# A change to a kernel

A Trainium2 kernel in raw Bass. Each change is traced through the code before it is run; then its result is given, and at the end why.

## The inputs

From the reference program:

~~~python
D_MODEL = 1024
BATCH = 1
SEQ = 256
DEPTH = 1
CHUNK = 64
MIX_WIDTH = D_MODEL
ATT_WIDTH = D_MODEL // 2
HD = 64
N_Q = ATT_WIDTH // HD
N_KV = 2
GROUP = N_Q // N_KV
ML_WIDTH = MIX_WIDTH - ATT_WIDTH
ML_H = 4
ML_D = ML_WIDTH // ML_H
CONV_W = 4
ROPE_THETA = 10000.0
ATT_Q_W = N_Q * HD
ATT_KV_W = N_KV * HD
IN_SIZES = (ATT_Q_W, ATT_KV_W, ATT_KV_W, ML_WIDTH, ML_WIDTH, ML_WIDTH, ML_WIDTH, ML_H, ML_H)
IN_WIDTH = ATT_Q_W + 2 * ATT_KV_W + 4 * ML_WIDTH + 2 * ML_H
N_MEM = 256
MEM_HEADS = 4
MEM_HD = D_MODEL // MEM_HEADS
N_EXPERTS = 32
TOP_K = 4
D_FF = D_MODEL
SWIGLU_LIMIT = 7.0
SWIGLU_ALPHA = 1.702
MOE_BLOCK = 256
DEEPNORM_ALPHA = (2.0 * DEPTH) ** 0.25
DEEPNORM_BETA = (8.0 * DEPTH) ** -0.25
LN_EPS = 1e-5
kernel_name = 'hybrid_swa_mlstm_moe_encoder_layer'
_drawn_inputs = setup_inputs
def setup_inputs(seed: int = 0) -> dict:
    key = jax.random.key(seed)
    ks = iter(jax.random.split(key, 32))
    nrm = lambda shape: jax.random.normal(next(ks), shape, jnp.float32)
    L = DEPTH
    beta = DEEPNORM_BETA
    col_scale = np.concatenate([
        np.ones(ATT_Q_W + ATT_KV_W), np.full(ATT_KV_W, beta),
        np.ones(2 * ML_WIDTH), np.full(ML_WIDTH, beta), np.ones(ML_WIDTH + 2 * ML_H)]).astype(np.float32)
    return {
        'x': nrm((BATCH, SEQ, D_MODEL)),
        'mem': nrm((BATCH, N_MEM, D_MODEL)),
        'w_in': nrm((L, D_MODEL, IN_WIDTH)) * (D_MODEL ** -0.5) * jnp.asarray(col_scale),
        'conv_w': nrm((L, CONV_W, 2 * ML_WIDTH)) * (CONV_W ** -0.5),
        'conv_b': 0.02 * nrm((L, 2 * ML_WIDTH)),
        'attn_sinks': 0.5 * nrm((L, N_Q)),
        'b_igate': 0.1 * nrm((L, ML_H)),
        'b_fgate': jnp.linspace(3.0, 6.0, ML_H)[None, :] + 0.1 * nrm((L, ML_H)),
        'mlstm_norm_w': 1.0 + 0.02 * nrm((L, ML_WIDTH)),
        'w_out': nrm((L, MIX_WIDTH, D_MODEL)) * (MIX_WIDTH ** -0.5) * beta,
        'ln1_g': 1.0 + 0.02 * nrm((L, D_MODEL)),
        'ln1_b': 0.02 * nrm((L, D_MODEL)),
        'w_cq': nrm((L, D_MODEL, D_MODEL)) * (D_MODEL ** -0.5),
        'w_ck': nrm((L, D_MODEL, D_MODEL)) * (D_MODEL ** -0.5),
        'w_cv': nrm((L, D_MODEL, D_MODEL)) * (D_MODEL ** -0.5) * beta,
        'w_co': nrm((L, D_MODEL, D_MODEL)) * (D_MODEL ** -0.5) * beta,
        'ln2_g': 1.0 + 0.02 * nrm((L, D_MODEL)),
        'ln2_b': 0.02 * nrm((L, D_MODEL)),
        'w_router': nrm((L, D_MODEL, N_EXPERTS)) * (D_MODEL ** -0.5),
        'b_router': 0.01 * nrm((L, N_EXPERTS)),
        'w_gu': nrm((L, N_EXPERTS, D_MODEL, 2 * D_FF)) * (D_MODEL ** -0.5) * beta,
        'b_gu': 0.02 * nrm((L, N_EXPERTS, 2 * D_FF)),
        'w_down': nrm((L, N_EXPERTS, D_FF, D_MODEL)) * (D_FF ** -0.5) * beta,
        'b_down': 0.02 * nrm((L, N_EXPERTS, D_MODEL)),
        'ln3_g': 1.0 + 0.02 * nrm((L, D_MODEL)),
        'ln3_b': 0.02 * nrm((L, D_MODEL)),
    }
def setup_inputs(seed=0):
    import zlib
    import numpy as np
    out = dict(_drawn_inputs(seed))
    spreads = {}
    factors = {'conv_b': 8.0,
     'attn_sinks': 56.068,
     'b_igate': 64.0,
     'mlstm_norm_w': 23.522,
     'b_router': 7.414,
     'b_gu': 8.0,
     'b_down': 6.277,
     'ln3_g': 8.03,
     'ln3_b': 7.986}
    for name, (base, spread) in spreads.items():
        noise = np.random.default_rng([zlib.crc32(name.encode()), seed]).standard_normal(out[name].shape)
        drawn = base * np.exp(spread * noise) if base else spread * noise
        out[name] = __import__('jax').numpy.asarray(drawn.astype(out[name].dtype))
    for name, factor in factors.items():
        out[name] = (out[name] * factor).astype(out[name].dtype)
    return out
~~~

## The kernel

This version passes the check below. Parts that the changes do not touch are left out, as marked.

~~~python
from contextlib import ExitStack
import concourse.bass as bass
from concourse import mybir
F32 = mybir.dt.float32
BF16 = mybir.dt.bfloat16
I32 = mybir.dt.int32
U32 = mybir.dt.uint32
ALU = mybir.AluOpType
ACT = mybir.ActivationFunctionType
AX_X = mybir.AxisListType.X
P = 128
D = 1024
SEQ = 256
TT = SEQ // P
KT = D // P
CHUNK = 64
NCHUNK = SEQ // CHUNK
HD = 64
# ... lines 19 to 27 left out
N_EXP = 32
TOP_K = 4
# ... lines 30 to 32 left out
DEEPNORM_ALPHA = 2.0 ** 0.25
# ... lines 34 to 41 left out
SLOTS = 32
GROUPS = P // SLOTS
Q = D // GROUPS
MAX_PASSES = N_EXP + (SEQ * TOP_K) // (SLOTS + 1) + 2
# ... lines 46 to 48 left out
SLOT = 4096
# ... lines 50 to 57 left out
UNIT_SLOT = [6, 4, 0, 8, 10, 2]
# ... lines 59 to 65 stand in the diff
def front_slot(piece):
    n = PIECES.index(piece)
    return n % FRONT_SLOTS, n // FRONT_SLOTS + (n % FRONT_SLOTS > 0)
def layer_program(nc, x, memT, x_kv, w_mq, w_in, conv_p, early, early_par, late, w_out, ln_p, ln2_cols, w_cq, w_ck, w_cv, w_co,
                  w_router, b_router, w_gu, b_gu, w_down, b_down, out):
    with ExitStack() as ctx:
        def sb(name, shape, dt=F32):
            return ctx.enter_context(nc.sbuf_tensor(name, shape, dt))
        def sem(name):
            return ctx.enter_context(nc.semaphore(name))
        ring = sb("ring", [P, RING * SLOT])
        res = sb("res", [P, TT, D])
# ... lines 78 to 86 stand in the diff
            return ring[:, i * SLOT:(i + 1) * SLOT]
# ... lines 88 to 97 left out
        tT = S11[:, 0:half].rearrange("p (k t) -> p k t", k=KT)
        lnp = S11[:, half:SLOT]
# ... lines 100 to 127 left out
        sinks, bgate, normw = (early_c[:, E_PAR:E_PAR + 8], early_c[:, E_PAR + 8:E_PAR + 16],
# ... lines 129 to 134 stand in the diff
        bdown3 = route_c[:, 0:4 * P].bitcast(BF16)
        iota = late_c[:, L_IOTA:L_IOTA + SLOTS]
        key_row = late_c[:, L_KEYROW:L_KEYROW + N_EXP]
        rank_at = late_c[:, L_RANK:L_RANK + N_EXP]
# ... lines 139 to 179 left out
        xg = wk[:, 0:256].rearrange("p (b g s) -> p b g s", b=2, g=GROUPS)
        xg_second = sm[:, 0:256].rearrange("p (b g s) -> p b g s", b=2, g=GROUPS)
# ... lines 182 to 189 left out
        sgm = wk[:, 1664:1664 + Q]
        actT = wk[:, 1920:1920 + 2 * P].rearrange("p (b g s) -> p b g s", b=2, g=GROUPS)
        bdown_parts = wk[:, 1152:1152 + D // 2].bitcast(BF16)
# ... lines 193 to 199 stand in the diff
        onehot = wk[:, 2176:2432].rearrange("p (j e) -> p j e", j=8)
# ... lines 201 to 203 left out
        own_count, keys, beaten, placed, pos_row, earlier, npass_row, npass_own = (wk[:, 512 + 32 * i:544 + 32 * i] for i in range(8))
# ... lines 205 to 213 left out
        first, last = wk[:, 2960:2961], wk[:, 2961:2962]
# ... lines 215 to 218 left out
        logits = wk[:, 3296:3360].rearrange("p (t e) -> p t e", t=TT)
        top8 = wk[:, 3104:3120].rearrange("p (t k) -> p t k", t=TT)
        idx8 = wk[:, 3120:3136].bitcast(U32).rearrange("p (t k) -> p t k", t=TT)
        eg = wk[:, 3144:3152].rearrange("p (t k) -> p t k", t=TT)
        rmax = wk[:, 3152:3154]
# ... lines 224 to 227 left out
        selm = wk[:, 3232:3296].rearrange("p (t e) -> p t e", t=TT)
# ... lines 229 to 244 left out
        asum = sm[:, 188:204].rearrange("p (t h) -> p t h", t=TT)
        asnk = sm[:, 204:220].rearrange("p (t h) -> p t h", t=TT)
        lst = sm[:, 220:244].rearrange("p (t c s) -> p t c s", t=TT, c=2)
        lag = sm[:, 244:248].rearrange("p (t s) -> p t s", t=TT)
# ... lines 249 to 259 stand in the diff
        sums_ready, third_ready, values_ready = sem("sums_ready"), sem("third_ready"), sem("values_ready")
# ... lines 261 to 267 left out
        router_landed, bdown_landed = sem("router_landed"), sem("bdown_landed")
        ln_landed = [sem(f"ln{i}_landed") for i in range(1, 4)]
# ... lines 270 to 281 left out
        var_ready, lnlog_ready, normed = sem("var_ready"), sem("lnlog_ready"), sem("normed")
# ... lines 283 to 285 left out
        rmax_ready, rexp_ready, sel_ready, rank_ready = sem("rmax_ready"), sem("rexp_ready"), sem("sel_ready"), sem("rank_ready")
        tables_ready = sem("tables_ready")
# ... lines 288 to 297 stand in the diff
        gcl_ready, sgm_ready, act_ready = sem("gcl_ready"), sem("sgm_ready"), sem("act_ready")
        scT_done, scT_ready, aT_done, aT_ready = sem("scT_done"), sem("scT_ready"), sem("aT_done"), sem("aT_ready")
        y_ready, scattered = sem("y_ready"), sem("scattered")
        xrows_ready, xgT_done = sem("xrows_ready"), sem("xgT_done")
# ... lines 302 to 305 left out
        weighted, spread_ready, scale_ready, shifted = sem("weighted"), sem("spread_ready"), sem("scale_ready"), sem("shifted")
        def columns(w, c0, n):
# ... lines 308 to 318 left out
        UNITS = ["akav", "mq", "mk", "aq", "ck0", "ck1", "cvA", "hmT", "pv",
# ... lines 320 to 323 left out
        taken = {u: pair_taken[i % 2] for i, u in enumerate(UNITS)}
        TAKEN_BEFORE = {u: sum(TAKES[w] for w in UNITS[i % 2:i:2]) for i, u in enumerate(UNITS)}
        def unit_banks(u):
            p_ = PAIR_COUNT[u][0]
            return psum[2 * p_], psum[2 * p_ + 1]
        def wait_unit(eng, u):
            eng.wait_ge(pair_ready[PAIR_COUNT[u][0]], PAIR_COUNT[u][1])
        def wait_piece_used(eng, piece):
# ... lines 332 to 343 left out
            else:
# ... lines 345 to 350 stand in the diff
            for i in range(HEAD):
                kk = slice(HEAD_K * i, HEAD_K * i + HEAD_K)
                sp.dma_start(head[:, kk, :], x_kv[:, kk, :]).then_inc(head_landed[i], 16)
            def load_piece(n, piece):
# ... lines 355 to 358 left out
                sp.dma_start(slot_view(s, width), columns(w, c0, width)).then_inc(slot_landed[s], 16)
# ... lines 360 to 373 left out
            def load_unit(e, u, i):
# ... lines 375 to 380 stand in the diff
                e, c = FILL_ORDER[n]
                s = chunk_slot(e, c)
                if n < RING:
# ... lines 384 to 391 left out
                    elif s == 10:
# ... lines 393 to 400 stand in the diff
                src = w_gu[bass.ds(e, 1), i].rearrange("o p n -> (o p) n") if i < 2 else w_down[bass.ds(e, 1)].rearrange("o p n -> (o p) n")
# ... lines 402 to 447 left out
            sp.dma_start(ln3p, ln_p[2:3].to_broadcast([P, 2 * D])).then_inc(ln_landed[2], 16)
            sp.wait_ge(last_ready, 1)
            sp.dma_start(out[P:2 * P, 0:512], res[:, 1, 0:512]).then_inc(stored, 16)
# ... lines 451 to 453 left out
            sp.dma_start(out[P:2 * P, 512:D], res[:, 1, 512:D]).then_inc(stored, 16)
            sp.wait_ge(final_ready, 2)
            sp.dma_start(out[0:P, 512:D], normal_rows[:, 512:D]).then_inc(stored, 16)
            sp.wait_ge(stored, 32 * TT)
        @block.gpsimd
        def _(pool):
            steps_done = [0]
            def link(ins):
                steps_done[0] += 1
                ins.then_inc(pool_step, 1)
                pool.wait_ge(pool_step, steps_done[0])
            nc.gpsimd.memset(ones, 1.0).then_inc(zero_done, 1)
            nc.gpsimd.memset(av[0:CHUNK, 0, :], 0.0)
            nc.gpsimd.memset(akT[:, 0:CHUNK], 0.0)
            nc.gpsimd.memset(epsc, LN_EPS)
            nc.gpsimd.memset(mv1[:, :, :, P:P + 1], 1.0)
            nc.gpsimd.memset(bgu_raw, 0.0).then_inc(zero_done, 1)
            pool.wait_ge(bgu_landed, 48)
            pool.wait_ge(parts_ready, 1)
# ... lines 473 to 488 left out
            nc.gpsimd.memset(lnm, 0.0).then_inc(bdown_split, 1)
# ... lines 490 to 513 left out
            link(tt(values[1][0], values[1][1], stage4, add))
# ... lines 515 to 524 stand in the diff
        def _(pe):
            mm = nc.tensor.matmul
            def open_unit(u):
                i = UNITS.index(u)
                if i > 1:
                    wait_taken(pe, UNITS[i - 2])
                return unit_banks(u)
            def close_unit(u, ins):
                ins.then_inc(pair_ready[PAIR_COUNT[u][0]], 1)
# ... lines 534 to 562 left out
            for k in range(KT):
# ... lines 564 to 566 left out
                for t in range(TT):
                    ins = mm(b1[:, VG * t:VG * t + VG], xk[:, k, t * P:(t + 1) * P], w[:, k, P:KV_W], start=k == 0 and t == 0, stop=k == KT - 1,
                             skip_group_check=True)
# ... lines 570 to 747 left out
            pe.wait_ge(router_scaled, 1)
# ... lines 749 to 776 left out
            def transpose_half(t, i, bank):
                for k in range(4 * i, 4 * i + 4):
                    ins = nc.tensor.transpose(bank[:, (k % 4) * P:(k % 4) * P + P], res[:, t, k * P:(k + 1) * P], ident)
# ... lines 780 to 791 stand in the diff
# ... lines 792 to 804 left out
            close_unit("x2T0", transpose_half(0, 1, b[1]))
            pe.wait_ge(co_sums, 4)
            last_product(Y, by_k(attended[1][1]), co_t4)
# ... lines 808 to 827 stand in the diff
            mm(psum[4][:, 32:64], strict, selm[:, 1, :], start=False, stop=True).then_inc(rank_ready, 1)
            for t in range(TT):
                ins = mm(psum[7][:, 32:64], ones, selm[:, t, :], start=t == 0, stop=t == 1)
# ... lines 831 to 833 left out
            def strip(bank, g):
# ... lines 835 to 843 stand in the diff
                ins.then_inc(gath_done, 1)
            def transpose_gathered():
                for b in range(2):
                    ins = nc.tensor.transpose(psum[5][:, b * P:(b + 1) * P], xrows.rearrange("p (q b) -> p b q", b=2)[:, b, :], ident)
                ins.then_inc(xgT_done, 1)
            def scatter(end=False):
                for t in range(TT):
                    for d in range(2):
                        r = slice(64 * d, 64 * d + 64)
                        ins = mm(psum[2 * t + d][:], scatT[r, t * P:(t + 1) * P], ysb[r, :], start=False, stop=end,
                                 skip_group_check=True)
# ... lines 855 to 858 left out
            wait_taken(pe, "logit")
# ... lines 860 to 867 left out
            def gate_and_up(bank, rows, words, c):
                w = words.rearrange("p (j n) -> p j n", j=2)
                for kk in range(2):
                    for g in range(GROUPS):
                        ins = mm(hidden(bank, g), rows[:, kk, c, :], half_columns(w[:, kk, :], g), start=False, stop=2 * c + kk == KT - 1,
                                 skip_group_check=True)
# ... lines 874 to 1033 left out
            with pe.Fori(heavy_turn + 1, LOOPS - 1) as it:
                for u in range(UNROLL):
# ... lines 1036 to 1041 stand in the diff
                all_passes(LOOPS - 1, u, ending=u == UNROLL - 1)
            total = pe.snap(passes, min_val=1, max_val=MAX_PASSES)
            pe.wait_ge(y_ready, total + 1)
            pe.wait_ge(scT_ready, total + 1)
            scatter(end=True)
            shifts = ln3p[:, D:2 * D]
            pe.wait_ge(ln_landed[2], 16)
# ... lines 1049 to 1055 stand in the diff
        @block.scalar
        def _(act_e):
            steps_done = [0]
            af = nc.scalar.activation
            def link(ins):
                steps_done[0] += 1
                ins.then_inc(act_step, 1)
                act_e.wait_ge(act_step, steps_done[0])
            act_e.dma_start(convp[:], conv_p).then_inc(conv_landed, 16)
            act_e.wait_ge(head_landed[HEAD - 1], 16)
            act_e.dma_start(early_c[:, E_PAR:E_W], early_par.rearrange("(o n) -> o n", o=1).to_broadcast([P, E_W - E_PAR])).then_inc(par_landed, 16)
# ... lines 1067 to 1077 left out
            af(av[CHUNK:P, 2, :], vals[0:CHUNK, 1, :], ACT.Copy).then_inc(taken["akav"], 1)
            wait_taken(act_e, "akav")
            SWAP = [(32 * i, 32 * (i ^ 1)) for i in range(4)]
            for d, o in SWAP:
                af(akrot[d:d + 32, :], akT[o:o + 32, CHUNK:], ACT.Copy).then_inc(krot_ready, 1)
            act_e.wait_ge(slot_landed[front_slot("mq")[0]], 16)
            act_e.dma_start(late_c[:], late[:, 0:L_W]).then_inc(late_landed, 16)
            act_e.dma_start(strict, late[:, L_STRICT:L_STRICT + P]).then_inc(late_landed, 16)
            for i in range(3):
# ... lines 1087 to 1093 stand in the diff
            af(sigq[:, 4:8], mkT, ACT.Sigmoid).then_inc(sig_ready, 1)
            nc.scalar.preload_act_table_set(EXP_LN)
            def take_T(u, dst, which=(0, 1)):
                wait_unit(act_e, u)
                for i in which:
                    af(dst[:, 2 * i:2 * i + 2, :], unit_banks(u)[i][:].rearrange("p (m t) -> p m t", m=2), ACT.Copy).then_inc(taken[u], 1)
            take_T("aq", aqT)
            act_e.wait_ge(mask_ready, TT)
            for b, s in enumerate((0, 0, 1)):
                for h in range(ML_H):
                    row = psum[6][:, h * P:(h + 1) * P] if b == 1 else masked[:, s, h, :]
                    af(decay[:, b, h, :], row, ACT.Exp, bias=csrc[:, s, h:h + 1], scale=-1.0).then_inc(decay_ready, 1)
            act_e.wait_ge(fm_ready, 1)
            af(dmin, fm, ACT.Exp, scale=-1.0).then_inc(dmin_ready, 1)
            act_e.wait_ge(decay_ready, 12)
            wait_taken(act_e, "aq")
            for d, o in SWAP:
                af(qrot[d:d + 32], aqT[o:o + 32], ACT.Copy).then_inc(qrot_ready, 1)
# ... lines 1112 to 1115 left out
            def copy_values(t, bank):
                af(mv1[:, t, :, 0:P], bank[:].rearrange("p (h d) -> p h d", h=ML_H), ACT.Copy).then_inc(mo_copied, 1)
            act_e.wait_ge(mo_product, 1)
            af(sigo[:, 0, :], psum[2][:], ACT.Copy).then_inc(mo_copied, 1)
            for t in range(TT):
                act_e.wait_ge(sco_ready, t + 1)
                for i in range(2):
                    af(prob[:, t, 4 * i:4 * i + 4, :], psum[4 + 2 * t + i][:].rearrange("p (h k) -> p h k", h=4), ACT.Copy,
                       scale=float(HD) ** -0.5).then_inc(sco_read, 1)
# ... lines 1125 to 1154 left out
            def rstd(first, t):
                act_e.wait_ge(var_ready, first + t + 1)
                link(af(lnt[:, 8 + t:9 + t], lag[:, t, 1:2], ACT.Ln, bias=epsc))
                af(lrs[:, t:t + 1], lnt[:, 8 + t:9 + t], ACT.Exp, scale=-0.5).then_inc(lnlog_ready, 1)
            def take_transposed(u, t, halves):
                wait_unit(act_e, u)
                for i in halves:
                    af(tT[:, 4 * i:4 * i + 4, t * P:(t + 1) * P], unit_banks(u)[i][:].rearrange("p (k t) -> p k t", k=4), ACT.Copy).then_inc(taken[u], 1)
            act_e.wait_ge(wo_product, 4)
            act_e.dma_start(lnp, ln_p[0:1].to_broadcast([P, 2 * D])).then_inc(ln_landed[0], 16)
# ... lines 1165 to 1172 left out
            def copy_query(t, i, bank):
                af(queries[t][i], bank[:].rearrange("p (m t) -> p m t", m=4), ACT.Copy).then_inc(cq_copied, 1)
# ... lines 1175 to 1189 left out
            for h in range(MEM_H):
                act_e.wait_ge(cpT_ready, h + 1)
                af(cPT[:, :, h, :], psum[4 + h][:].rearrange("p (m t) -> p m t", m=2), ACT.Copy).then_inc(cpT_read, 1)
# ... lines 1193 to 1216 stand in the diff
            act_e.wait_ge(tables_ready, 1)
# ... lines 1218 to 1220 left out
            def sigmoid(j):
                act_e.wait_ge(gcl_ready, j + 1)
                af(sgm, gcl, ACT.Sigmoid, scale=SWIGLU_ALPHA).then_inc(sgm_ready, 1)
# ... lines 1224 to 1250 stand in the diff
                one_pass(j)
# ... lines 1252 to 1266 left out
            af(rstd_last, ident, ACT.Copy, scale=lrs[:, 0:1]).then_inc(spread_ready, 1)
            for i in range(2):
                act_e.wait_ge(shifted, i + 1)
                af(normal_rows[:, 512 * i:512 * i + 512], psum[6 + i][:], ACT.Copy).then_inc(final_ready, 1)
        @block.vector
        def _(dve):
            steps_done = [0]
            v = nc.vector
            def link(ins):
                steps_done[0] += 1
                ins.then_inc(dve_step, 1)
                dve.wait_ge(dve_step, steps_done[0])
            def bc(ap, shape):
                return ap.to_broadcast(shape)
# ... lines 1281 to 1379 left out
            for b in range(3):
# ... lines 1381 to 1390 stand in the diff
                    link(v.memset(prob[0:CHUNK, 0, :, 0:CHUNK], -BIG))
# ... lines 1392 to 1394 left out
                v.tensor_tensor(prob[:, t], prob[:, t], bc(amax[:, t].rearrange("p (h o) -> p h o", o=1), [P, N_Q, P]), ALU.subtract).then_inc(pmax_ready, 1)
# ... lines 1396 to 1402 left out
            for t in range(TT):
# ... lines 1404 to 1407 left out
                v.tensor_tensor(prob[:, t], prob[:, t], bc(asum[:, t].rearrange("p (h o) -> p h o", o=1), [P, N_Q, P]), ALU.mult).then_inc(prob_ready, 1)
            def add_values(t, bank):
                vals = mv1[:, t, :, 0:P]
                v.tensor_tensor(vals, vals, bank[:].rearrange("p (h d) -> p h d", h=ML_H), ALU.add).then_inc(mo_added, 1)
# ... lines 1412 to 1624 left out
            dve.wait_ge(co_added, 6)
# ... lines 1626 to 1633 stand in the diff
            dve.wait_ge(co_added, 8)
            link(half_statistics(1, 1))
            v.bn_aggr(lag[:, 1, :], lst[:, 1].rearrange("p c s -> p (c s)")).then_inc(var_ready, 1)
            dve.wait_ge(var_ready, TT + 2)
            dve.wait_ge(low_ready, 1)
# ... lines 1639 to 1671 stand in the diff
            count_row = psum[7][:, 32:64]
            link(v.tensor_tensor(steps, bc(count_row[:, 0:1], [P, SEQ // SLOTS]), thresholds, ALU.is_gt))
# ... lines 1674 to 1678 left out
            link(v.tensor_scalar(beaten, keys, key_own, None, ALU.is_gt))
# ... lines 1680 to 1690 stand in the diff
            halves = thresholds.rearrange("p (o i two) -> p o i two", o=1, two=2)
            v.tensor_tensor(steps_of[:, :, :, 0], bc(count_row.rearrange("p (e o) -> p e o", o=1), [P, N_EXP, SEQ // SLOTS // 2]),
                            bc(halves[:, :, :, 0], [P, N_EXP, SEQ // SLOTS // 2]), ALU.is_gt)
            link(v.tensor_tensor(steps_of[:, :, :, 1], bc(rounding.rearrange("p (e o) -> p e o", o=1), [P, N_EXP, SEQ // SLOTS // 2]),
# ... lines 1695 to 1715 left out
            v.tensor_scalar(nwt[:, 12:13], rel[:, 0:1], 0.0, None, ALU.mult).then_inc(y_ready, 1)
# ... lines 1717 to 1745 left out
            def passes_till(place, least):
# ... lines 1747 to 1753 stand in the diff
                    ins.then_inc(dve_step, 1)
                    dve.wait_ge(dve_step, j * STEPS + (loop_base + count[0]))
# ... lines 1756 to 1761 stand in the diff
                dve.wait_ge(sgm_ready, j + 1)
                chain(v.tensor_tensor(sgm, sgm, gcl, ALU.mult))
                v.scalar_tensor_tensor(out=act, in0=ucl, scalar=1.0, in1=sgm, op0=ALU.add, op1=ALU.mult).then_inc(act_ready, 1)
                dve.wait_ge(aT_done, j + 1)
                v.tensor_copy(actT, psum[4][:, 0:2 * P].rearrange("p (b g s) -> p b g s", b=2, g=GROUPS)).then_inc(aT_ready, 1)
                dve.wait_ge(scT_done, j + 1)
                dve.wait_ge(hot_ready, j + 2)
                mark_gates(chain)
# ... lines 1770 to 1788 stand in the diff
            tail = [0]
            def link(ins):
                tail[0] += 1
                ins.then_inc(tail_step, 1)
                dve.wait_ge(tail_step, tail[0])
            for t in range(TT):
# ... lines 1795 to 1798 left out
                v.bn_aggr(lag[:, t, :], lst[:, t].rearrange("p c s -> p (c s)")).then_inc(var_ready, 1)
            dve.wait_ge(ln_landed[2], 16)
# ... lines 1801 to 1807 left out
            newton(lrs, lag[:, :, 1], 2, nwt[:, 8:10]).then_inc(scale_ready, 1)
# ... lines 1809 to 1816 left out
def tables():
# ... lines 1818 to 1829 left out
    late = np.zeros((P, L_STRICT + P), f)
# ... lines 1831 to 1838 left out
    late[:, L_RANK:L_RANK + N_EXP] = np.array(RANK_AT, f)[None, :]
    late[:, L_THR:L_THR + SEQ // SLOTS] = np.arange(SEQ // SLOTS)[None, :] * SLOTS
    late[:, L_THR] = -1.0
    late[:, L_KEY] = np.tile(keys, GROUPS)
# ... lines 1843 to 1848 stand in the diff
    import numpy as np
    import concourse.bacc as bacc
    from concourse.bass_utils import run_bass_kernel_spmd
    early, late = tables()
# ... lines 1853 to 1860 left out
    arrays = {
        "x": lay(x[0]), "memT": lay(mem[0].T), "x_kv": x_kv, "w_mq": w_mq, "w_in": lay(w_in),
        "conv_p": lay(conv.reshape(CONV_W + 1, 8, P).transpose(2, 1, 0)),
        "early": early,
# ... lines 1865 to 1871 stand in the diff
    }
    arrays = {f"in_{k}": np.asarray(a) for k, a in arrays.items()}
# ... lines 1874 to 1879 left out
~~~

## The check

Each version is built for the chip and then run in the instruction-level simulator with its race detector on. The run must end, and the outputs must be finite and agree with the reference within bounds. A version can fail by a data race, a semaphore race, a deadlock, NaN or inf, wrong values, a read of memory that it has not written, or a refusal by the build. The simulator fills memory that was never written with NaN and refuses most reads of bytes that still belong to an earlier tile. The race detector takes semaphore waits and drains, with what follows from them, as order. Queue order serves between TensorE's matmuls and transposes, except in the row-tile case below; on another engine it does not order a compute instruction's write after an earlier compute instruction's read, whatever the distance. It also counts as data races, when nothing orders them, two engines on one PSUM bank and 32-partition quadrant, reads included; two matmuls from different row tiles of one tiling mode into one bank and quadrant; and two Pool instructions in which different Q7 cores both read or both write the same 16 partitions, the cores being counted from each operand's start partition. A wait on an engine's compute instruction covers its earlier compute instructions. Most reads of SBUF or PSUM bytes last written under another tensor's name are refused, padding included.

## Change 1, to the kernel above

~~~diff
--- before.py
+++ after.py
@@ -59,7 +59,7 @@
 FILL_ORDER = [(0, 2), (0, 0), (0, 1), (0, 4), (0, 5), (0, 3), (1, 1), (1, 2), (1, 0), (1, 4), (1, 5), (1, 3)]
 E_TRI, E_COS, E_SIN, E_NEG, E_POS, E_PAR = 0, 128, 384, 640, 768, 896
 E_W = E_PAR + 8 + 8 + ML_W
-L_ID, L_IOTA, L_KEYROW, L_RANK, L_THR, L_KEY, L_E, L_SEL, L_AID, L_W = 0, 128, 192, 224, 256, 264, 265, 266, 268, 396
+L_ID, L_IOTA, L_KEYROW, L_RANK, L_THR, L_KEY, L_E, L_SEL, L_ALPHA, L_AID, L_STACK, L_W = 0, 128, 192, 224, 256, 264, 265, 266, 267, 268, 396, 428
 L_STRICT = L_W
 ROWS = 3 * 8
 L_EVEN = L_STRICT + P
@@ -78,9 +78,10 @@
         late_c = sb("late_c", [P, L_W])
         route_c = sb("route_c", [P, 4 * P])
         brow = sb("brow", [P, N_EXP])
+        shift_rows = sb("shift_rows", [P, Q])
         convp = sb("convp", [P, 8, CONV_W + 1])
         bgu3 = sb("bgu3", [P, 2 * D_FF], BF16)
-        sm = sb("sm", [P, 400])
+        sm = sb("sm", [P, 318])
         wk = sb("wk", [P, 3424])
         psum = [ctx.enter_context(nc.psum_tensor(f"bank{i}", [P, 512], F32)) for i in range(8)]
         def slot_words(i):
@@ -129,6 +130,8 @@
                                early_c[:, E_PAR + 16:E_PAR + 16 + ML_W])
         ident = late_c[:, L_ID:L_ID + P]
         scaled_ident = late_c[:, L_AID:L_AID + P]
+        stack_ident = late_c[:, L_STACK:L_STACK + N_EXP]
+        alpha_col = late_c[:, L_ALPHA:L_ALPHA + 1]
         first_sel = late_c[:, L_SEL:L_SEL + 1]
         ones, strict = route_c[:, 0:P], route_c[:, P:2 * P]
         router_w = route_c[:, 2 * P:4 * P].rearrange("p (k e) -> p k e", k=KT)
@@ -193,7 +196,7 @@
         bdown_raw, bdown_rest = S9[:, D:2 * D], S8[:, 0:D]
         bias_w = wk[:, 0:256].rearrange("p (k e) -> p k e", k=KT)
         router_sums, router_rows = wk[:, 256:320], wk[:, 320:384]
-        rstd_diag = wk[:, 1664:1664 + P]
+        router_strips = wk[:, 0:2 * P]
         others = wk[:, 448:512].rearrange("p (t e) -> p t e", t=TT)
         shift = wk[:, 384:448].rearrange("p (t e) -> p t e", t=TT)
         ysb = wk[:, 2176:2688]
@@ -249,11 +252,12 @@
         lrs = sm[:, 248:250]
         cmax = sm[:, 250:258]
         csum = sm[:, 258:266]
-        lnt = sm[:, 266:282]
-        nwt = sm[:, 282:298]
-        epsc = sm[:, 298:299]
-        ln2g, ln2b = sm[:, 300:300 + KT], sm[:, 308:308 + KT]
-        lnm = sm[:, 316:318]
+        lnt = sm[:, 266:276]
+        nwt = sm[:, 276:292]
+        epsc = sm[:, 292:293]
+        ln2g, ln2b = sm[:, 294:294 + KT], sm[:, 302:302 + KT]
+        shift_cols = sm[:, 310:318].rearrange("p (b g) -> p b g", b=2)
+        lnm = sm[:, 286:288]
         unit_landed = [sem(f"unit_landed{i}") for i in range(UNROLL * UNITS_PER_EXPERT)]
         slot_landed = {i: sem(f"slot_landed{i}") for i in (*range(FRONT_SLOTS), *range(FRONT_SLOTS, RING, 2))}
         cq_product, cq_sums, cq_copied, cq_added = sem("cq_product"), sem("cq_sums"), sem("cq_copied"), sem("cq_added")
@@ -288,10 +292,10 @@
         order_ready = sem("order_ready")
         co_product, co_sums, co_added = sem("co_product"), sem("co_sums"), sem("co_added")
         low_ready, low_taken = sem("low_ready"), sem("low_taken")
-        rstd_ready, x2_ready, router_scaled = sem("rstd_ready"), sem("x2_ready"), sem("router_scaled")
+        rstd_ready, router_scaled = sem("rstd_ready"), sem("router_scaled")
         osel_ready, bias_used = sem("osel_ready"), sem("bias_used")
         centred, scaled_rows, lnm_ready = sem("centred"), sem("scaled_rows"), sem("lnm_ready")
-        high_ready, high_taken = sem("high_ready"), sem("high_taken")
+        strips_done, strips_taken, shift_landed = sem("strips_done"), sem("strips_taken"), sem("shift_landed")
         bdown_split, bdown_moved = sem("bdown_split"), sem("bdown_moved")
         chunk_used = [sem(f"chunk_used{c}") for c in range(EXP_CHUNKS)]
         hot_ready, hotg_ready, gath_done, xg_ready = sem("hot_ready"), sem("hotg_ready"), sem("gath_done"), sem("xg_ready")
@@ -345,6 +349,7 @@
                 wait_unit(eng, piece)
         def wait_taken(eng, u):
             eng.wait_ge(taken[u], TAKEN_BEFORE[u] + TAKES[u])
+        logit_sums = psum[7][:, 2 * N_EXP:4 * N_EXP]
         block = ctx.enter_context(nc.Block())
         @block.sync
         def _(sp):
@@ -375,6 +380,8 @@
                 at = UNIT_SLOT[u * UNITS_PER_EXPERT + i] * SLOT
                 src = w_gu[bass.ds(e, 1), i].rearrange("o p n -> (o p) n") if i < 2 else w_down[bass.ds(e, 1)].rearrange("o p n -> (o p) n")
                 sp.dma_start(ring[:, at:at + 2 * SLOT], src).then_inc(unit_landed[u * UNITS_PER_EXPERT + i], 16)
+            for i in range(GROUPS):
+                sp.dma_start(shift_rows[32 * i:32 * i + 1, :], ln_p[1:2, D + Q * i:D + Q * i + Q]).then_inc(shift_landed, 16)
             for n in range(UNROLL * EXP_CHUNKS):
                 if n == LATE_AT:
                     load_piece(PIECES.index(LATE_PIECE), LATE_PIECE)
@@ -393,8 +400,7 @@
                         sp.wait_ge(cpT_ready, MEM_H)
                     else:
                         wait_unit(sp, "logit")
-                        sp.wait_ge(x2_ready, 1)
-                        sp.wait_ge(high_ready, 1)
+                        sp.wait_ge(centred, 3)
                 load_piece_of_expert(e, c)
             def load_last_pieces(e, i, used):
                 at = UNIT_SLOT[UNITS_PER_EXPERT + i]
@@ -515,10 +521,6 @@
             link(tt(values[1][1], values[1][1], stage5, add))
             wait_taken(pool, "cvB2")
             tt(values[0][1], values[0][1], stage3, add).then_inc(values_ready, 1)
-            low_cols = res[:, 1, 0:512]
-            pool.wait_ge(ln_landed[1], 16)
-            pool.wait_ge(scaled_rows, 1)
-            nc.gpsimd.tensor_tensor(low_cols, low_cols, lnp[:, D:D + 512], ALU.add).then_inc(x2_ready, 1)
             pool.wait_ge(tables_ready, 1)
             nc.gpsimd.tensor_copy(bdown3, bdown_parts).then_inc(bdown_moved, 1)
         @block.tensor
@@ -780,12 +782,20 @@
                 return ins
             def router(t, i, bank):
                 for k in range(4 * i, 4 * i + 4):
-                    ins = mm(bank[:, t * N_EXP:(t + 1) * N_EXP], tT[:, k, t * P:(t + 1) * P], router_w[:, k, :], start=k == 0, stop=k == KT - 1)
+                    f = slice(N_EXP * (k % 4), N_EXP * (k % 4) + N_EXP)
+                    ins = mm(bank[f, 0:P], router_w[:, k, :], tT[:, k, t * P:(t + 1) * P], start=i == 0, stop=i == 1, skip_group_check=True)
                 return ins
+            def sum_strips(t):
+                pe.wait_ge(strips_taken, t + 1)
+                return mm(logit_sums[:, t * N_EXP:(t + 1) * N_EXP], router_strips[:, t * P:(t + 1) * P], stack_ident, start=True, stop=True)
             def open_sum(t, d):
                 mm(psum[2 * t + d][:], no_rows[:, 0:P], no_rows, start=True, stop=False, skip_group_check=True)
             def add_rows(t, d):
                 mm(psum[2 * t + d][:], scaled_ident, res[:, t, d * 512:(d + 1) * 512], start=False, stop=False, skip_group_check=True)
+                for i in range(2):
+                    r = slice(64 * d + 32 * i, 64 * d + 32 * i + 1)
+                    mm(psum[2 * t + d][:, Q * i:Q * i + Q], alpha_col[r, :].to_broadcast([1, P]), shift_rows[r, :], start=False, stop=False,
+                       skip_group_check=True)
             last_product(X, by_k(attended[0][0]), co_quarter[0][0])
             wait_taken(pe, "oT1")
             last_product(Y, by_k(attended[0][1]), co_quarter[1][0])
@@ -808,20 +818,17 @@
             pe.wait_ge(co_added, 6)
             b = open_unit("x2T1")
             transpose_half(1, 0, b[0]).then_inc(low_ready, 1)
-            lg = open_unit("logit")[0]
-            router(0, 0, lg)
-            router(0, 1, lg)
+            lg = open_unit("logit")
+            router(0, 0, lg[0])
+            router(0, 1, lg[0]).then_inc(strips_done, 1)
             pe.wait_ge(co_added, 8)
             close_unit("x2T1", transpose_half(1, 1, b[1]))
             pe.wait_ge(low_taken, 1)
-            router(1, 0, lg)
+            router(1, 0, lg[1])
+            sum_strips(0)
             wait_taken(pe, "x2T1")
-            close_unit("logit", router(1, 1, lg))
-            mm(psum[5][:], ident, lnp[:, D + 512:2 * D], start=True, stop=False)
-            pe.wait_ge(spread_ready, 1)
-            pe.wait_ge(centred, 2)
-            mm(psum[5][:], rstd_diag, res[:, 1, 512:D], start=False, stop=True).then_inc(high_ready, 1)
-            pe.wait_ge(normed, TT + 1)
+            router(1, 1, lg[1]).then_inc(strips_done, 1)
+            close_unit("logit", sum_strips(1))
             pe.wait_ge(sel_ready, 1)
             mm(psum[4][:, 0:32], strict, selm[:, 0, :], start=True, stop=True)
             mm(psum[4][:, 32:64], ones, selm[:, 0, :], start=True, stop=False)
@@ -835,9 +842,8 @@
                 return psum[bank][SLOTS * g:SLOTS * g + SLOTS, :]
             def gather(first=False):
                 for t in range(TT):
-                    if first and t == 1:
-                        pe.wait_ge(x2_ready, 1)
-                        pe.wait_ge(high_taken, 1)
+                    if first:
+                        pe.wait_ge(scaled_rows, 2 * t + 1)
                     for g in range(GROUPS):
                         ins = mm(strip(6, g)[:, 0:Q], hot[:, t, :], res[:, t, Q * g:Q * g + Q],
                                  start=t == 0, stop=t == 1, skip_group_check=True)
@@ -1036,6 +1042,7 @@
                     all_passes(it, u)
             for u in range(UNROLL):
                 if u == UNROLL - 1:
+                    pe.wait_ge(shift_landed, 16 * GROUPS)
                     for t in range(TT):
                         for d in range(2):
                             add_rows(t, d)
@@ -1049,7 +1056,7 @@
             for i in range(2):
                 mm(psum[6 + i][:], ident, shifts[:, 512 * i:512 * i + 512], start=True, stop=False)
             keep_warm(5)
-            pe.wait_ge(spread_ready, 2)
+            pe.wait_ge(spread_ready, 1)
             for i in range(2):
                 pe.wait_ge(weighted, i + 1)
                 mm(psum[6 + i][:], rstd_last, res[:, 0, 512 * i:512 * i + 512], start=False, stop=True).then_inc(shifted, 1)
@@ -1087,7 +1094,7 @@
                 act_e.dma_start(bgu_raw[N_EXP * i:N_EXP * (i + 1), :], b_gu).then_inc(bgu_landed, 16)
             act_e.dma_start(router_w, w_router.rearrange("(k p) n -> p k n", p=P)).then_inc(router_landed, 16)
             act_e.dma_start(brow[:], b_router.rearrange("(o n) -> o n", o=1).to_broadcast([P, N_EXP])).then_inc(router_landed, 16)
-            act_e.dma_start(sm[:, 300:300 + 2 * KT], ln2_cols).then_inc(router_landed, 16)
+            act_e.dma_start(sm[:, 294:294 + 3 * KT], ln2_cols).then_inc(router_landed, 16)
             wait_taken(act_e, "mq")
             af(sigq[:, 0:4], mqT, ACT.Sigmoid).then_inc(sig_ready, 1)
             wait_taken(act_e, "mk")
@@ -1193,24 +1200,26 @@
             take_T("oT0", tT[:, 0:4])
             take_T("oT1", tT[:, 4:8])
             act_e.wait_ge(co_product, 4)
-            act_e.dma_start(lnp, ln_p[1:2].to_broadcast([P, 2 * D])).then_inc(ln_landed[1], 16)
+            act_e.dma_start(lnp[:, 0:D], ln_p[1:2, 0:D].to_broadcast([P, D])).then_inc(ln_landed[1], 16)
             rstd(TT, 0)
             take_transposed("x2T0", 0, (0, 1))
             act_e.wait_ge(low_ready, 1)
             af(tT[:, 0:4, P:2 * P], unit_banks("x2T1")[0][:].rearrange("p (k t) -> p k t", k=4), ACT.Copy).then_inc(low_taken, 1)
-            rstd(TT, 1)
+            act_e.wait_ge(strips_done, 1)
+            af(router_strips[:, 0:P], unit_banks("logit")[0][:, 0:P], ACT.Copy).then_inc(strips_taken, 1)
             wait_unit(act_e, "x2T1")
             af(tT[:, 4:8, P:2 * P], unit_banks("x2T1")[1][:].rearrange("p (k t) -> p k t", k=4), ACT.Copy).then_inc(taken["x2T1"], 1)
-            act_e.wait_ge(centred, 1)
+            rstd(TT, 1)
+            act_e.wait_ge(strips_done, 2)
+            af(router_strips[:, P:2 * P], unit_banks("logit")[1][:, 0:P], ACT.Copy).then_inc(strips_taken, 1)
+            act_e.wait_ge(centred, 2)
             act_e.wait_ge(rstd_ready, 2)
+            af(res[:, 0, :], res[:, 0, :], ACT.Copy, scale=lrs[:, 0:1]).then_inc(scaled_rows, 1)
             af(res[:, 1, 0:512], res[:, 1, 0:512], ACT.Copy, scale=lrs[:, 1:2]).then_inc(scaled_rows, 1)
-            af(rstd_diag, ident, ACT.Copy, scale=lrs[:, 1:2]).then_inc(spread_ready, 1)
-            act_e.wait_ge(high_ready, 1)
-            af(res[:, 1, 512:D], psum[5][:], ACT.Copy).then_inc(high_taken, 1)
+            act_e.wait_ge(centred, 3)
+            af(res[:, 1, 512:D], res[:, 1, 512:D], ACT.Copy, scale=lrs[:, 1:2]).then_inc(scaled_rows, 1)
             act_e.wait_ge(gath_done, 1)
             af(xrows, psum[6][:, 0:Q], ACT.Copy).then_inc(xrows_ready, 1)
-            act_e.wait_ge(xgT_done, 1)
-            af(wk[:, 0:2 * P], psum[5][:, 0:2 * P], ACT.Copy).then_inc(xg_ready, 1)
             act_e.wait_ge(rmax_ready, 1)
             for t in range(TT):
                 af(eg[:, t, :], top8[:, t, 0:TOP_K], ACT.Exp, bias=rmax[:, t:t + 1], accum_out=rsum[:, t:t + 1]).then_inc(rexp_ready, 1)
@@ -1224,27 +1233,25 @@
             def gates(j):
                 act_e.wait_ge(scT_done, j + 1)
                 af(scatT, psum[7][:, 0:SEQ], ACT.Copy).then_inc(scT_ready, 1)
-            def gathered(j, columns):
+            def gathered(j):
                 act_e.wait_ge(gath_done, j + 1)
                 af(xrows, psum[6][:, 0:Q], ACT.Copy).then_inc(xrows_ready, 1)
-                act_e.wait_ge(xgT_done, j + 1)
-                af(columns, psum[5][:, 0:2 * P], ACT.Copy).then_inc(xg_ready, 1)
             def rows_out(j):
                 act_e.wait_ge(chunk_used[5], j + 1)
                 af(ysb, psum[7][:], ACT.Copy).then_inc(y_ready, 1)
             def one_pass(j):
                 sigmoid(j)
                 gates(j)
-                gathered(j + 1, wk[:, 0:2 * P])
+                gathered(j + 1)
                 rows_out(j)
             def two_passes(j):
-                gathered(j + 1, sm[:, 0:2 * P])
+                gathered(j + 1)
                 gates(j)
                 sigmoid(j)
                 sigmoid(j + 1)
                 rows_out(j)
                 gates(j + 1)
-                gathered(j + 2, wk[:, 0:2 * P])
+                gathered(j + 2)
                 rows_out(j + 1)
             till_first = passes_till(0, 1)
             with act_e.Fori(0, till_first) as j:
@@ -1381,10 +1388,9 @@
                 v.scalar_tensor_tensor(out=decay[:, b], in0=psum[5 + b][:].rearrange("p (h t) -> p h t", h=ML_H), scalar=float(P) ** -0.5,
                                        in1=decay[:, b], op0=ALU.mult, op1=ALU.mult).then_inc(wts_ready, 1)
             def newton(y, var, n, tmp):
-                link(v.tensor_tensor(tmp, y, y, ALU.mult))
-                link(v.scalar_tensor_tensor(out=tmp, in0=var, scalar=epsc, in1=tmp, op0=ALU.add, op1=ALU.mult))
-                link(v.tensor_scalar(tmp, tmp, -0.5, 1.5, ALU.mult, ALU.add))
-                return v.tensor_tensor(y, y, tmp, ALU.mult)
+                link(v.scalar_tensor_tensor(out=tmp, in0=var, scalar=epsc, in1=y, op0=ALU.add, op1=ALU.mult))
+                link(v.scalar_tensor_tensor(out=tmp, in0=tmp, scalar=-0.5, in1=y, op0=ALU.mult, op1=ALU.mult))
+                return v.scalar_tensor_tensor(out=y, in0=tmp, scalar=1.5, in1=y, op0=ALU.add, op1=ALU.mult)
             def window_softmax(t):
                 dve.wait_ge(sco_read, 2 * t + 2)
                 if t == 0:
@@ -1626,8 +1632,8 @@
             half_statistics(1, 0)
             wait_unit(dve, "x2T0")
             dve.wait_ge(ln_landed[1], 16)
-            link(v.scalar_tensor_tensor(out=res[:, 0, :], in0=res[:, 0, :], scalar=lag[:, 0, 0:1], in1=lnp[:, 0:D], op0=ALU.subtract, op1=ALU.mult))
-            v.scalar_tensor_tensor(out=res[:, 0, :], in0=res[:, 0, :], scalar=lrs[:, 0:1], in1=lnp[:, D:2 * D], op0=ALU.mult, op1=ALU.add).then_inc(normed, 1)
+            v.scalar_tensor_tensor(out=res[:, 0, :], in0=res[:, 0, :], scalar=lag[:, 0, 0:1], in1=lnp[:, 0:D], op0=ALU.subtract,
+                                   op1=ALU.mult).then_inc(centred, 1)
             dve.wait_ge(co_product, 7)
             dve.wait_ge(co_added, 7)
             add_product(1, 1, Y).then_inc(co_added, 1)
@@ -1639,33 +1645,30 @@
             v.scalar_tensor_tensor(out=res[:, 1, 0:512], in0=res[:, 1, 0:512], scalar=lag[:, 1, 0:1], in1=lnp[:, 0:512], op0=ALU.subtract,
                                    op1=ALU.mult).then_inc(centred, 1)
             fold(1)
+            def add_shift(j, columns):
+                dve.wait_ge(xgT_done, j + 1)
+                v.tensor_tensor(columns, psum[5][:, 0:2 * P].rearrange("p (b g s) -> p b g s", b=2, g=GROUPS),
+                                bc(shift_cols.rearrange("p b (g o) -> p b g o", o=1), [P, 2, GROUPS, SLOTS]), ALU.add).then_inc(xg_ready, 1)
+            wait_unit(dve, "logit")
+            for t in range(TT):
+                v.scalar_tensor_tensor(out=logits[:, t, :], in0=logit_sums[:, t * N_EXP:(t + 1) * N_EXP], scalar=lrs[:, t:t + 1], in1=shift[:, t, :],
+                                       op0=ALU.mult, op1=ALU.add).then_inc(taken["logit"], 1)
+            wait_taken(dve, "logit")
+            for t in range(TT):
+                ins = v.max(top8[:, t, :], logits[:, t, :])
+            link(ins)
+            link(v.memset(top8[:, :, TOP_K:8], 3.0e38))
+            for t in range(TT):
+                ins = v.match_replace(others[:, t, :], top8[:, t, :], logits[:, t, :], -3.0e38)
+            link(ins)
+            v.tensor_tensor(selm, others, logits, ALU.not_equal).then_inc(sel_ready, 1)
             wait_unit(dve, "x2T1")
             v.scalar_tensor_tensor(out=res[:, 1, 512:D], in0=res[:, 1, 512:D], scalar=lag[:, 1, 0:1], in1=lnp[:, 512:D], op0=ALU.subtract,
                                    op1=ALU.mult).then_inc(centred, 1)
-            wait_unit(dve, "logit")
-            for t in range(TT):
-                v.scalar_tensor_tensor(out=logits[:, t, :], in0=unit_banks("logit")[0][:, t * N_EXP:(t + 1) * N_EXP], scalar=lrs[:, t:t + 1], in1=shift[:, t, :],
-                                       op0=ALU.mult, op1=ALU.add).then_inc(taken["logit"], 1)
-            wait_taken(dve, "logit")
-            for t in range(TT):
-                ins = v.max(top8[:, t, :], logits[:, t, :])
-            link(ins)
-            link(v.memset(top8[:, :, TOP_K:8], 3.0e38))
-            for t in range(TT):
-                ins = v.match_replace(others[:, t, :], top8[:, t, :], logits[:, t, :], -3.0e38)
-            link(ins)
-            v.tensor_tensor(selm, others, logits, ALU.not_equal).then_inc(sel_ready, 1)
-            for t in range(TT):
-                ins = v.max_index(idx8[:, t, :], top8[:, t, :], logits[:, t, :])
-            link(ins)
-            v.tensor_scalar(rmax, top8[:, :, 0], -1.0, None, ALU.mult).then_inc(rmax_ready, 1)
             dve.wait_ge(rank_ready, 1)
             rank = psum[4][:, 0:64].rearrange("p (t e) -> p t e", t=TT)
             link(v.tensor_tensor(hot, bc(rank[:, :, 0:1], [P, TT, SLOTS]), bc(iota.rearrange("p (o s) -> p o s", o=1), [P, TT, SLOTS]), ALU.is_equal))
             v.tensor_tensor(hot, hot, bc(selm[:, :, 0:1], [P, TT, SLOTS]), ALU.mult).then_inc(hot_ready, 1)
-            v.tensor_tensor(onehot.rearrange("p (t k) e -> p t k e", t=TT),
-                            bc(iota[:, 0:N_EXP].rearrange("p (o q e) -> p o q e", o=1, q=1), [P, TT, TOP_K, N_EXP]),
-                            bc(idx8[:, :, 0:TOP_K].rearrange("p t (k o) -> p t k o", o=1), [P, TT, TOP_K, N_EXP]), ALU.is_equal)
             link(v.tensor_copy(dest, rank))
             v.memset(nwt[:, 14:15], 0.0).then_inc(aT_ready, 1)
             dve.wait_ge(rank_ready, 2)
@@ -1680,11 +1683,19 @@
             link(v.reduce_sum(rank_own, beaten, AX_X))
             link(v.scalar_tensor_tensor(out=placed, in0=rank_at, scalar=rank_own, in1=iota[:, 0:N_EXP], op0=ALU.is_equal, op1=ALU.mult))
             link(v.reduce_sum(pos, placed, AX_X))
+            add_shift(0, xg)
             link(v.transpose(pos_row, bc(pos, [P, N_EXP])))
             link(v.scalar_tensor_tensor(out=placing[:, 2, :], in0=pos_row, scalar=e_col, in1=iota[:, 0:N_EXP], op0=ALU.is_equal, op1=ALU.mult))
             link(v.reduce_sum(at_place[:, 2:3], placing[:, 2, :], AX_X))
             link(v.transpose(placed_rows[:, 2 * N_EXP:3 * N_EXP], bc(at_place[0:N_EXP, 2:3], [N_EXP, N_EXP])))
             v.tensor_copy(eid_i[0:1, :], placed_rows[0:1, 2 * N_EXP:3 * N_EXP]).then_inc(order_ready, 1)
+            for t in range(TT):
+                ins = v.max_index(idx8[:, t, :], top8[:, t, :], logits[:, t, :])
+            link(ins)
+            v.tensor_scalar(rmax, top8[:, :, 0], -1.0, None, ALU.mult).then_inc(rmax_ready, 1)
+            v.tensor_tensor(onehot.rearrange("p (t k) e -> p t k e", t=TT),
+                            bc(iota[:, 0:N_EXP].rearrange("p (o q e) -> p o q e", o=1, q=1), [P, TT, TOP_K, N_EXP]),
+                            bc(idx8[:, :, 0:TOP_K].rearrange("p t (k o) -> p t k o", o=1), [P, TT, TOP_K, N_EXP]), ALU.is_equal)
             link(v.tensor_scalar(rounding, pos_row, float(HEAVY_AT), float(SLOTS), ALU.is_equal, ALU.mult))
             link(v.tensor_tensor(rounding, rounding, count_row, ALU.add))
             steps_of = over.rearrange("p e (i two) -> p e i two", two=2)
@@ -1747,7 +1758,7 @@
                 return dve.value_load(cum_i[0:1, place:place + 1], min_val=least, max_val=MAX_PASSES - N_EXP + least)
             STEPS = 7
             loop_base = steps_done[0]
-            def one_pass(j, bank=4):
+            def one_pass(j, bank=4, columns=None):
                 count = [0]
                 def chain(ins):
                     count[0] += 1
@@ -1756,6 +1767,8 @@
                 dve.wait_ge(gath_done, j + 1)
                 mark_tokens(chain)
                 sum_tokens()
+                if columns is not None:
+                    add_shift(j + 1, columns)
                 dve.wait_ge(chunk_used[3], j + 1)
                 v.tensor_scalar(gcl, psum[bank][:, 0:Q], LIMIT, None, ALU.min).then_inc(gcl_ready, 1)
                 chain(v.tensor_scalar(ucl, psum[bank][:, Q:2 * Q], LIMIT, -LIMIT, ALU.min, ALU.max))
@@ -1770,19 +1783,21 @@
                 dve.wait_ge(bias_used, j + 1)
                 mark_expert(chain)
                 assert count[0] == STEPS
+                if columns is None:
+                    add_shift(j + 1, xg)
             till_first = passes_till(0, 1)
             with dve.Fori(0, till_first) as j:
                 one_pass(j)
             till_second = passes_till(1, 3)
             with dve.Fori(till_first, till_second, 2) as j:
-                one_pass(j)
+                one_pass(j, columns=xg_second)
                 one_pass(j + 1, bank=6)
             till_heavy = passes_till(HEAVY_AT - 1, HEAVY_AT + 1)
             with dve.Fori(till_second, till_heavy) as j:
                 one_pass(j)
             past_heavy = passes_till(HEAVY_AT, HEAVY_AT + 3)
             with dve.Fori(till_heavy, past_heavy, 2) as j:
-                one_pass(j)
+                one_pass(j, columns=xg_second)
                 one_pass(j + 1, bank=6)
             with dve.Fori(past_heavy, passes_till(N_EXP - 1, N_EXP + 2)) as j:
                 one_pass(j)
@@ -1843,6 +1858,8 @@
     late[:, L_E] = np.tile(e, GROUPS)
     late[0:3 * N_EXP:N_EXP, L_SEL] = 1.0
     late[:, L_AID:L_AID + P] = np.eye(P) * DEEPNORM_ALPHA
+    late[:, L_STACK:L_STACK + N_EXP] = np.tile(np.eye(N_EXP), (GROUPS, 1))
+    late[:, L_ALPHA] = DEEPNORM_ALPHA
     return early, late
 def kernel(x, mem, w_in, conv_w, conv_b, attn_sinks, b_igate, b_fgate, mlstm_norm_w, w_out, ln1_g, ln1_b, w_cq, w_ck, w_cv, w_co,
            ln2_g, ln2_b, w_router, b_router, w_gu, b_gu, w_down, b_down, ln3_g, ln3_b):
@@ -1865,7 +1882,8 @@
         "early_par": np.concatenate([attn_sinks[0], b_igate[0], b_fgate[0], mlstm_norm_w[0]]),
         "late": late, "w_out": lay(w_out[0]),
         "ln_p": np.stack([np.concatenate([ln1_g[0], ln1_b[0]]), np.concatenate([ln2_g[0], ln2_b[0]]), np.concatenate([ln3_g[0], ln3_b[0]])]),
-        "ln2_cols": np.concatenate([ln2_g[0].reshape(KT, P).T, ln2_b[0].reshape(KT, P).T], axis=1),
+        "ln2_cols": np.concatenate([ln2_g[0].reshape(KT, P).T, ln2_b[0].reshape(KT, P).T,
+                                    ln2_b[0].reshape(GROUPS, P, 2).transpose(1, 2, 0).reshape(P, KT)], axis=1),
         "w_cq": lay(w_cq[0]), "w_ck": lay(w_ck[0]), "w_cv": lay(w_cv[0]), "w_co": lay(w_co[0]),
         "w_router": lay(w_router[0]), "b_router": lay(b_router[0]), "w_gu": lay(w_gu[0].reshape(N_EXP, 2, 2, P, 2, 2 * D_FF).transpose(0, 1, 3, 2, 4, 5).reshape(N_EXP, 2, P, 2 * SLOT)), "b_gu": lay(b_gu[0]),
         "w_down": lay(w_down[0].reshape(N_EXP, 2, 2, P, 2, D).transpose(0, 3, 1, 2, 4, 5).reshape(N_EXP, P, 2 * SLOT)), "b_down": lay(b_down[0]),
~~~

### Trace

1. Hunks in order.
- Constants: `L_ALPHA`=267, `L_STACK`=396, `L_W`=428.
- New `shift_rows` [128,256]; `sm` shrinks to 318 columns.
- Views `stack_ident`, `alpha_col`; `router_strips` = `wk[:, 0:256]` replaces `rstd_diag`.
- `lnt` shrinks and `nwt`, `epsc`, `ln2g/b` move; `shift_cols` 310:318; `lnm` 286:288.
- Semaphores: `x2_ready`, `high_*` out; `strips_done`, `strips_taken`, `shift_landed` in.
- `logit_sums` = `psum[7][:, 64:128]`.
- SP: four DMAs into `shift_rows`; a slot wait becomes `centred` 3.
- Pool: the add on `res[:,1,0:512]` goes.
- PE: `router` transposed into strips, `sum_strips`, extra matmuls in `add_rows`, new gather waits, `spread_ready` 1.
- ACT: narrower `lnp` load, strip copies, three scalings of `res`, `xg` copies removed.
- DVE: shorter `newton`, `centred` on tile 0, `add_shift`, `max_index` block moved.
- Host tables and a third block in `ln2_cols`.

2. `newton`. Before: tmp = (var+eps)·y², then −0.5·tmp+1.5, then times y. After: tmp = (var+eps)·y; tmp = −0.5·tmp·y; y = (tmp+1.5)·y. The algebra agrees. Three links become two; `loop_base = steps_done[0]` follows by itself.

3. `sm` layout. The DMA covers 294:318, 24 columns, and `ln2_cols` has 8+8+8. `lnt` has 10 columns; `rstd` uses 8 and 9. `lnm` 286:288 is `nwt[:, 10:12]`; printed uses of `nwt` are 8:10, 12:13, 14:15, none overlapping. Other uses of `nwt` and `lnt` are left out. `shift_cols[p,b,g]` = beta[256g+2p+b]; `transpose_gathered` takes column 2q+b of strip g to partition q. The indices match.

4. Counts. `centred`: 1 tile 0, 2 tile 1 low half, 3 high half. ACT waits 2 before scaling tile 0 and the low half, 3 before the high half. `scaled_rows` runs 1, 2, 3; gather waits 1 for t=0, 3 for t=1. Could different increments meet a wait? All three come from ACT in queue order, so no. `spread_ready` before the tail: the `rstd_diag` increment is gone, and the wait drops from 2 to 1. PE's `normed` wait goes with DVE's increment; other `normed` waits are left out. SP's `centred` 3 covers the last DVE read of `lnp[:, 512:D]`. `shift_landed` is waited at the full 64.

5. Cycle check around the logits. PE: `strips_done` 1, wait `co_added` 8, close x2T1, wait `low_taken`, `sum_strips(0)` needs `strips_taken` 1. ACT gives `low_taken`, then waits `strips_done` 1, copies, then takes x2T1, then `rstd(TT,1)`, then strip 2. DVE's `fold(1)` needs that `rstd`, which needs x2T1 closed and `var_ready`, both earlier on PE and DVE. PE's close of "logit" needs only ACT. `centred` 3 comes before DVE's `rank_ready` wait, so gather is not starved. No cycle.

6. Router values. Column tile k%4 of `lg[t]` gets chunks k and k+4; `start=i == 0` clears only its own quadrant. `sum_strips` computes stripsᵀ @ `stack_ident`, the sum of the four strips per token and expert. Both `sum_strips` set start on bank 7: the first result keeps its data, only bits clear. DVE reads bank 7 after `wait_unit(dve, "logit")`; the count matmuls into `psum[7][:, 32:64]` follow `sel_ready`. Which banks "logit" owns, and PE's earlier writes of bank 7, are left out. `router_strips` overlays `bias_w` and `xg`; `add_shift(0, xg)` writes there after `xgT_done`, a PE instruction later than `sum_strips(1)`, which orders it. The `bias_w` readers are left out.

7. `add_shift` in the loop. Single pass j: `add_shift(j+1, xg)` sits after `chunk_used[3]` j+1, so the gate matmuls have read `xg`. Pair (j, j+1): `add_shift(j+1, xg_second)` early, `add_shift(j+2, xg)` at the end of the second pass. `xg_ready` counts one per pass, as on ACT before. Bank 5 moves from an ACT reader to a DVE reader; the PE loop body that waits on `xg_ready` is left out. Empty slots now hold beta instead of 0; their scatter gates are built in lines left out.

8. Moved `max_index` block. `idx8`, `rmax`, `onehot` are written later. ACT waits `rmax_ready` after the `xrows` copy, which DVE's `add_shift(0)` needs through `xgT_done`; ACT's copy precedes its wait, so DVE proceeds. `onehot` is followed by a linked instruction, which covers it.

9. `add_rows`, run by hand. Calls are (t,d) = (0,0), (0,1), (1,0), (1,1), banks 0 to 3. Call (0,0) issues:
- `mm(psum[0][:], scaled_ident, res...)`, K=128, the full array;
- i=0: r = 0:1, K=1, output `psum[0][:, 0:256]`, operands starting at partition 0;
- i=1: r = 32:33, K=1, output `psum[0][:, 256:512]`, operands starting at partition 32.
For d=1 the rows are 64 and 96, both into bank 1; then the same for banks 2 and 3. Values: row 64d+32i holds beta[256(2d+i):…], which lands on columns 512d+256i, times alpha. Every row read was written by an SP DMA, waited at 64.

10. Do the two K=1 matmuls collide? The Trainium skill, "TensorE: Matmul & The Clock Gate", says the row tile position follows the start partition of the operands and that small-K matmuls in distinct row groups run concurrently. So i=0 is row tile 0 and i=1 row tile 32, of one tiling mode. M=128, so each writes all four quadrants of the same bank. The Trainium skill, "PSUM — Partial Sum Buffer", says different row tiles may not access one bank at the same time, that software must synchronise them, and that disjoint columns in a bank and quadrant still collide. Between the two instructions stands no `then_inc` and no `wait_ge`; `pe.wait_ge(shift_landed, 16 * GROUPS)` precedes the whole group. `skip_group_check` concerns accumulation groups and adds no order. The existing `scatter` uses row halves r = 0:64 and 64:128 but sends them to different banks `2*t+d`; the new pair shares one. The check does not accept queue order across row tiles, so this pair is an unordered bank conflict on every schedule.

11. Build legality of those operands. Start partitions 0, 32, 64, 96 match the tile positions the skill allows. `alpha_col[r, :].to_broadcast([1, P])` is a zero-step fp32 stationary operand; the Trainium skill does not say whether it is accepted. Space: `shift_rows` adds 1024 B, `late_c` 128 B, `sm` gives back 328 B per partition; the total cannot be formed.

12. Weighing. The counts, cycles and index maps in steps 2 to 8 close on printed lines or rest on lines left out. A build refusal over the broadcast operand or space would come first but is not shown by anything printed. The one certain fault is step 10: rows 0 and 32 into `psum[0]`, reached in the last unrolled pass, with the same pattern on banks 1 to 3. The forecast is a data race, a PSUM bank conflict between row tiles in `add_rows`.

Verdict before the run: it fails with a data race (chance of passing: 10 in 100).

### Result

The version failed with a data race.

~~~text
PsumBankConflict: PSUM bank conflict (core 0): PE WRITE(bank0) and the earlier PE WRITE(bank0) both use PSUM bank 0, partitions 0-31, and nothing orders them: the earlier instruction is PE instruction #4258 and engine PE is only synchronized with PE instructions through #4236. PSUM collision: two Tensor Engine matmuls from different row tiles (stationary operands at SBUF partitions 0 and 32, tiling mode 32x128) write the same PSUM bank quadrant (partitions 0-127 and 0-127) without ordering. The PE array runs different row tiles of one tiling mode concurrently; on trn2 this is NRT error 1004 (PSUM_COLLISION) at 4 or more fp32 columns per matmul and silently wrong sums at 1-2 columns.
Prior Instruction I-2583 :  PE Matmult out=[dt.float32@bank0_set:[[512, 128], [1, 256]]] in=[dt.float32@shift_rows_set:[[256, 1], [1, 256]], dt.float32@late_c_set+267:[[428, 1], [0, 128]]] start_tensor_calc=False stop_tensor_calc=False tile_size=(32, 128) tile_position=(0, 0) 
Current Instruction I-2584 :  PE Matmult out=[dt.float32@bank0_set+256:[[512, 128], [1, 256]]] in=[dt.float32@shift_rows_set+8192:[[256, 1], [1, 256]], dt.float32@late_c_set+13963:[[428, 1], [0, 128]]] start_tensor_calc=False stop_tensor_calc=False tile_size=(32, 128) tile_position=(32, 0) 
~~~

## Trying a fix

Step 10 found this: I-2583 and I-2584 are the K=1 matmuls of `add_rows` for bank 0, at tile positions (0, 0) and (32, 0) in mode 32x128. PE is synchronized only through #4236, before #4258. A completed wait must separate i=0 from i=1 in all four banks.

~~~diff
--- before.py
+++ after.py
@@ -297,4 +297,5 @@
         centred, scaled_rows, lnm_ready = sem("centred"), sem("scaled_rows"), sem("lnm_ready")
         strips_done, strips_taken, shift_landed = sem("strips_done"), sem("strips_taken"), sem("shift_landed")
+        shift_added = sem("shift_added")
         bdown_split, bdown_moved = sem("bdown_split"), sem("bdown_moved")
         chunk_used = [sem(f"chunk_used{c}") for c in range(EXP_CHUNKS)]
@@ -793,8 +794,11 @@
             def add_rows(t, d):
                 mm(psum[2 * t + d][:], scaled_ident, res[:, t, d * 512:(d + 1) * 512], start=False, stop=False, skip_group_check=True)
-                for i in range(2):
-                    r = slice(64 * d + 32 * i, 64 * d + 32 * i + 1)
-                    mm(psum[2 * t + d][:, Q * i:Q * i + Q], alpha_col[r, :].to_broadcast([1, P]), shift_rows[r, :], start=False, stop=False,
-                       skip_group_check=True)
+            def add_shift_rows(i):
+                for t in range(TT):
+                    for d in range(2):
+                        r = slice(64 * d + 32 * i, 64 * d + 32 * i + 1)
+                        ins = mm(psum[2 * t + d][:, Q * i:Q * i + Q], alpha_col[r, :].to_broadcast([1, P]), shift_rows[r, :], start=False, stop=False,
+                                 skip_group_check=True)
+                return ins
             last_product(X, by_k(attended[0][0]), co_quarter[0][0])
             wait_taken(pe, "oT1")
@@ -1047,4 +1051,7 @@
                         for d in range(2):
                             add_rows(t, d)
+                    add_shift_rows(0).then_inc(shift_added, 1)
+                    pe.wait_ge(shift_added, 1)
+                    add_shift_rows(1)
                 all_passes(LOOPS - 1, u, ending=u == UNROLL - 1)
             total = pe.snap(passes, min_val=1, max_val=MAX_PASSES)
~~~

The i=0 matmuls use row tiles 0 and 64 in separate banks. Their last one raises `shift_added`, and the wait covers all four before row tiles 32 and 96 enter those banks. The wait depends only on earlier PE work, so it closes no cycle. One more semaphore is needed, probably within the limit. Wrong values from empty slots or a conflict in the left-out last pass could still have been hidden, but seem less likely. Chance of passing: 82 in 100.

The patched version failed with a data race.

~~~text
PsumBankConflict: PSUM bank conflict (core 0): PE WRITE(bank5) and the earlier DVE READ(bank5) both use PSUM bank 5, partitions 0-31, and nothing orders them: the earlier instruction is DVE instruction #1292 and engine PE is only synchronized with DVE instructions through #1282. Two engines may not access one 2048-byte PSUM bank within the same 32-partition quadrant at the same time, reads included and whether or not their bytes overlap (here partitions 0-127 on DVE and 0-127 on PE): the bank is one single-ported RAM per partition and the hardware does not arbitrate. On trn2 the NEFF runs to completion and NRT reports TRAINIUM_NC_ERROR_TYPE_PSUM_COLLISION (NRT_EXEC_COMPLETED_WITH_ERR, code 1004), a colliding read can return corrupted data and a colliding Activation or DVE write is mostly dropped; measured for every pairing of a PE write, an Activation read or write and a DVE read or write in one block, clean across quadrants and across banks. Order the two with a semaphore wait, or put them on different banks. (neuron-cc's scheduler fences such pairs, in a pass concourse does not run
~~~

### A second try, on top of the first

The first fault is gone: the message now names a DVE read and a PE write of bank 5, which the first conflict had hidden. The change moved the `xg` copy from ACT to DVE. ACT's bank 5 copy preceded `rows_out`, so PE's tail wait on `y_ready` covered it. In a single pass DVE's `add_shift(j + 1, xg)` now comes last, after `mark_expert`, and neither `y_ready` nor `scT_ready` covers it. That matches #1292 against #1282. The instruction lines are cut from the message; the later PE write is likely in `keep_warm(5)`, whose body is left out, after the last pass. No next pass waits on `xg_ready` there. The first `add_shift` and one per pass bring `xg_ready` to `total + 1`; PE has to wait for that before `keep_warm(5)`.

~~~diff
--- before.py
+++ after.py
@@ -1063,4 +1063,5 @@
             for i in range(2):
                 mm(psum[6 + i][:], ident, shifts[:, 512 * i:512 * i + 512], start=True, stop=False)
+            pe.wait_ge(xg_ready, total + 1)
             keep_warm(5)
             pe.wait_ge(spread_ready, 1)
~~~

The wait orders the last DVE read of bank 5 before the tail's PE writes. Its count follows the printed increments: one before the loops and one per pass. DVE reaches its last increment before any wait on the tail's PE work, so no cycle should arise. The main risk is that the write lies in a left-out line of the ending pass, before this wait. Wrong values or another tail conflict could also show. Chance of passing: 76 in 100.

The patched version passed the check.

The pass confirms both waits; the patched version was not run on a chip. They cure both conflicts and keep the change whole. Given up: i=1 matmuls no longer overlap i=0 ones, and the tail waits for DVE's last `add_shift`. "must separate" is too strong: separate banks or full-K operands would also do. #1292 against #1282 locates neither instruction. The pass narrows the place of the write: a wait cures only writes behind it, and besides `keep_warm(5)` the PE lines printed behind the new one write banks 6 and 7 only. The body of `keep_warm` is left out, so the write itself is inferred.

## Why change 1 failed

The rule is in the Trainium skill, "PSUM — Partial Sum Buffer": different row tiles of one tiling mode may not write one bank and quadrant at once, and software must order them. Before the change `add_rows` held one full-K matmul, so queue order served; `scatter` sends its two row tiles to different banks.

The second fault rests on the same page. An ACT or VectorE read and a TensorE write may not meet in one bank and quadrant. When the reader moves to another engine, a wait that covered the old reader through its queue need not cover the new one.

A chip could be harmed by both (not run on a chip). The first gives error 1004 at 4 or more fp32 columns, and these matmuls write 256. The second gives the same error when the read and the write overlap in time, and the read can return wrong data.

The trace in hindsight. Steps 9 and 10 decided the first result and hold. Step 7 saw bank 5 pass from an ACT reader to a DVE reader, but looked for its guard only in the loop body; the tail's printed waits on `y_ready` and `scT_ready` were not rechecked, and step 12's "one certain fault" left the second one unseen.

Step 5 is false in "PE's close of "logit" needs only ACT". ACT's second strip copy stands behind `rstd(TT, 1)`, which waits on DVE's `var_ready`, and PE waits on `co_added` 8. No cycle follows, since DVE gives both before `wait_unit(dve, "logit")`.

The results settle step 11 for the build: it accepted the zero-step stationary operand and the space. How a chip handles that operand was not tried. The patched version's pass bears out the values of steps 3, 6 and 7 within the check's bounds.

To carry over. When a change adds matmuls that use only some of the array's rows (K of 64 or less) and whose operands start at different partitions, list the PSUM bank and quadrants each one writes. Two different row tiles of one tiling mode on one bank and quadrant need a semaphore wait or an explicit drain between them, separate banks or quadrants, one common row tile or a full-K form, even when their columns are disjoint. When a change moves a PSUM read to another engine, recheck every access that another engine makes to the same bank and quadrant, those after the loop included, for an order against the new reader.
